# A change to a kernel

A Trainium2 kernel in Tile for eight cores. Each change is traced through the code before it is run; then its result is given, and at the end why.

## The inputs

From the reference program:

~~~python
D_MODEL = 1024
BATCH = 1
SEQ = 512
DEPTH = 2
GRID_W = 64
CTX_LEN = 256
N_MIXERS = 3
EPS = 1e-6
POOL_WINDOWS = (2, 4, 8, 16)
POOL_GROUPS = 4
POOL_GW = D_MODEL // POOL_GROUPS
HEAD_DIM = 128
N_HEADS = D_MODEL // HEAD_DIM
N_KV_HEADS = N_HEADS // 2
QKV_WIDTH = (N_HEADS + 2 * N_KV_HEADS) * HEAD_DIM
ROPE_BASE = 10000.0
Q_BLOCK = 128
CHUNK = 128
GMLP_HALF = 2 * D_MODEL
GMLP_GROUPS = 8
GMLP_GW = GMLP_HALF // GMLP_GROUPS
D_FF = 4 * D_MODEL
kernel_name = "hybrid_pool_gqa_gmlp_dit_block"
_drawn_inputs = setup_float32
def setup_float32(seed: int = 0) -> dict:
    key = jax.random.key(0)
    ks = jax.random.split(key, 24)
    f32 = jnp.float32
    D = D_MODEL
    nP, nA, nG = n_layers_of(0), n_layers_of(1), n_layers_of(2)
    def nrm(k, shape, s):
        return jax.random.normal(k, shape, f32) * s
    return {
        "x": nrm(ks[0], (BATCH, SEQ, D), 1.0),
        "c": nrm(ks[1], (BATCH, D), 1.0),
        "ctx": nrm(ks[2], (BATCH, CTX_LEN, D), 1.0),
        "c_ctx": nrm(ks[3], (D,), 1.0),
        "ada_w": nrm(ks[4], (DEPTH, D, 6 * D), 0.5 * D ** -0.5),
        "ada_b": nrm(ks[5], (DEPTH, 6 * D), 0.02),
        "norm_g": 1.0 + nrm(ks[6], (DEPTH, 2, D), 0.02),
        "mlp_w1": nrm(ks[7], (DEPTH, D, D_FF), D ** -0.5),
        "mlp_w2": nrm(ks[8], (DEPTH, D_FF, D), D_FF ** -0.5),
        "pool_w": nrm(ks[9], (nP, POOL_GROUPS, POOL_GW, POOL_GW), POOL_GW ** -0.5),
        "pool_scale": 1.0 + nrm(ks[10], (nP, D), 0.02),
        "attn_w_qkv": nrm(ks[11], (nA, D, QKV_WIDTH), D ** -0.5),
        "attn_w_o": nrm(ks[12], (nA, N_HEADS * HEAD_DIM, D), (N_HEADS * HEAD_DIM) ** -0.5),
        "attn_q_g": 1.0 + nrm(ks[13], (nA, HEAD_DIM), 0.02),
        "attn_k_g": 1.0 + nrm(ks[14], (nA, HEAD_DIM), 0.02),
        "gm_w_in": nrm(ks[15], (nG, D, 2 * GMLP_HALF), D ** -0.5),
        "gm_ln_g": 1.0 + nrm(ks[16], (nG, GMLP_HALF), 0.02),
        "gm_ln_b": nrm(ks[17], (nG, GMLP_HALF), 0.02),
        "gm_ws": nrm(ks[18], (nG, GMLP_GROUPS, CHUNK, CHUNK), CHUNK ** -0.5),
        "gm_bs": nrm(ks[19], (nG, GMLP_GROUPS, CHUNK), 0.02),
        "gm_w_out": nrm(ks[20], (nG, GMLP_HALF, D), GMLP_HALF ** -0.5),
        "final_g": 1.0 + nrm(ks[21], (D,), 0.02),
    }
def setup_float32(seed=0):
    import zlib
    import numpy as np
    out = dict(_drawn_inputs(seed))
    spreads = {}
    factors = {'ctx': 5.938,
     'norm_g': 4.136,
     'pool_scale': 8.0,
     'attn_q_g': 26.809,
     'attn_k_g': 28.134,
     'final_g': 7.471}
    for name, (base, spread) in spreads.items():
        noise = np.random.default_rng([zlib.crc32(name.encode()), seed]).standard_normal(out[name].shape)
        drawn = base * np.exp(spread * noise) if base else spread * noise
        out[name] = __import__('jax').numpy.asarray(drawn.astype(out[name].dtype))
    for name, factor in factors.items():
        out[name] = (out[name] * factor).astype(out[name].dtype)
    return out
def setup_inputs():
    return {k: jnp.asarray(v).astype(jnp.bfloat16) for k, v in setup_float32(0).items()}
~~~

## The kernel

This version passes the check below.

~~~python
import numpy as np
import concourse.bass as bass
from concourse import mybir
from concourse.expressions import smax, smin
from concourse.masks import make_identity
F32 = mybir.dt.float32
BF16 = mybir.dt.bfloat16
F16 = mybir.dt.float16
ALU = mybir.AluOpType
ACT = mybir.ActivationFunctionType
AX = mybir.AxisListType
EPS = 1e-6
SEMS = 30
WINDOWS = (2, 4, 8, 16)
def input_shard_spec():
    X = ("core_a", "core_b", "hbm")
    return {
        "ada_w": (None, None, X),
        "ada_b": (None, X),
        "mlp_w1": (None, None, X),
        "mlp_w2": (None, X, None),
        "attn_w_o": (None, X, None),
    }
def pool_table():
    tab = np.zeros((8, 128, 5, 96), np.float32)
    for core in range(8):
        for length, own, halo, row0, col0 in ((512, 64, 80, 0, 0), (256, 32, 48, 80, 64)):
            start = min(max(own * core - 8, 0), length - halo)
            for i in range(own):
                pos = own * core + i
                for g, win in enumerate(WINDOWS):
                    lo, hi = max(pos - win // 2, 0), min(pos + win - win // 2, length)
                    tab[core, row0 + lo - start : row0 + hi - start, g, col0 + i] = 1.0 / (hi - lo)
                    tab[core, row0 + pos - start, g, col0 + i] -= 1.0
                tab[core, row0 + pos - start, 4, col0 + i] = 1.0
    return tab.astype(np.float16).reshape(8 * 128, 5 * 96)
def rope_table():
    pos = np.arange(512).reshape(8, 2, 32).transpose(1, 0, 2).reshape(-1)
    inv = 10000.0 ** (-np.arange(0, 64, 2, dtype=np.float64) / 64)
    ang_r, ang_c = inv[:, None] * (pos // 64)[None], inv[:, None] * (pos % 64)[None]
    cos = np.concatenate([np.cos(ang_r)] * 2 + [np.cos(ang_c)] * 2)
    sin = np.concatenate([np.sin(ang_r)] * 2 + [np.sin(ang_c)] * 2)
    rot = np.zeros((128, 128))
    for base in (0, 64):
        for i in range(32):
            rot[base + 32 + i, base + i] = -1.0
            rot[base + i, base + 32 + i] = 1.0
    return np.concatenate([cos, sin, rot], 1).astype(np.float16)
def kernel(tc, ins, outs):
    nc = tc.nc
    out = outs[0]
    ptab_d = nc.inline_tensor(pool_table(), name="pool_table")
    rtab_d = nc.inline_tensor(rope_table(), name="rope_table")
    with (
        tc.sbuf_pool(name="const", bufs=1) as cp,
        tc.sbuf_pool(name="work", bufs=1) as wp,
        tc.sbuf_pool(name="rot", bufs=2) as rp,
        tc.psum_pool(name="ps", bufs=4) as pp,
        tc.psum_pool(name="ps2", bufs=2) as pp2,
    ):
        VAR = (0, 0, 1)
        def psum(name):
            return pp.tile([128, 512], F32, name=name, tag="one")
        def psum2(name):
            return pp2.tile([128, 2, 512], F32, name=name, tag="two")
        def kt(ps, n):
            return ps[:, 0 : 8 * n].rearrange("p (k t) -> p k t", k=8)
        def const(shape, dt, name, tag=None):
            return cp.tile(shape, dt, name=name, **({"tag": tag} if tag else {}))
        mods = [const([128, 48, 2], F32, f"mods{l}") for l in range(2)]
        m_all = [const([128, 8, 8, 16], F16, f"m0_all{s}") for s in range(2)]
        m_all += [const([128, 8, 8, 32], F16, f"m0_all{s}") for s in (2, 3)]
        m1_all = [const([128, 8, 8, 16], F16, f"m1_all{t}") for t in range(4)]
        a_all = [const([128, 8, 8, 32], F16, f"a_all{s}") for s in range(3)]
        rcv = [const([128, 8, 256], BF16, f"rcv{s}") for s in range(3)]
        rcvo = [const([128, 8, 128], BF16, f"rcvo{t}") for t in range(4)]
        rcv1 = [const([128, 8, 128], BF16, f"rcv1{t}") for t in range(3)]
        rcv1 += [const([128, 8, 64], BF16, f"rcv13{h}") for h in range(2)]
        fin = const([112, 8, 1024], BF16, "fin")
        finv = [fin[32 * t : 32 * t + 16] for t in range(4)]
        shared = [t[:] for t in (*mods, *m_all, *m1_all, *a_all, *rcv, *rcvo, *rcv1)] + finv
        adaw = [const([128, 8, 768], BF16, f"adaw{l}", f"aw{l}") for l in range(2)]
        w1 = [const([128, 8, 512], BF16, "w1_0", "wa")]
        w2 = [const([128, 4, 1024], BF16, "w2_0", "wb")]
        wo = const([128, 1024], BF16, "wo")
        rtab = const([128, 1152], F16, "rtab")
        poolw = const([128, 4, 2, 256], BF16, "poolw")
        idb = const([128, 128], BF16, "idb")
        idh = const([128, 128], F16, "idh")
        ones = const([128, 128], BF16, "ones")
        ones_h = const([128, 128], BF16, "ones_h")
        epst = const([128, 1], F32, "epst")
        S1 = const([16, 128], BF16, "S1")
        S2 = const([52, 128], BF16, "S2")
        S3 = const([10, 128], BF16, "S3")
        xt = const([128, 1024], BF16, "xt")
        ptab = const([128, 5, 96], F16, "ptab")
        def rsqrt_eps(dst, src):
            nc.scalar.activation(dst, src, ACT.Ln, bias=epst[:])
            nc.scalar.activation(dst, dst, ACT.Exp, scale=-0.5)
        with (
            tc.collective(replica_groups=[list(range(8))], shared_outs=shared, sems=SEMS) as cc,
            tc.manual_schedule(),
        ):
            sems = list(cc.sems)
            def bcast(dst, src, **kw):
                sem = sems.pop(0)
                inc = cc.remote_dma_broadcast_einops(dst, src, remote_sem=sem, **kw)
                return lambda full: cc.wait_inc(sem, inc, acquire=[full])
            def gather(dst, src):
                bcast(dst[:].rearrange("p r k t -> p r (k t)"), src[:].rearrange("p k t -> p (k t)"),
                      repeat="R p f -> S p R f")(dst[:])
            def scatter(dst, src):
                bcast(dst[:], src[:].rearrange("p s d t -> p s (d t)"), rearrange="R p S f -> S p R f")(dst[:])
            def gate(t):
                nc.gpsimd.memset(t, 0.0)
            vecsrc = lambda ap: ap.rearrange("(a b) -> a b", b=128)
            adasrc = [ins["ada_w"][l, :, :].rearrange("(k p) n -> p k n", p=128) for l in range(2)]
            nc.scalar.dma_start(out=S1[0:8, :], in_=vecsrc(ins["c"][0, :]))
            nc.scalar.dma_start(out=S1[8:16, :], in_=vecsrc(ins["c_ctx"][:]))
            nc.scalar.preload_act_table_set("natural_log_exp_and_others")
            for kk in range(3):
                nc.sync.dma_start(out=adaw[0][:, 2 * kk : 2 * kk + 2, :], in_=adasrc[0][:, 2 * kk : 2 * kk + 2, :])
            nc.scalar.dma_start(out=S2[0:12, :], in_=ins["ada_b"][:, :].rearrange("l (a b) -> (l a) b", b=128))
            nc.vector.memset(epst[:], EPS)
            nc.vector.memset(ones[:], 1.0 / 1024)
            nc.vector.memset(ones_h[:], 1.0 / 128)
            make_identity(nc, idb[:])
            nc.vector.tensor_copy(idh[:], idb[:])
            pid = nc.gpsimd.partition_id()
            s_lat = smin(smax(pid * 64 - 8, 0), 432)
            s_ctx = smin(smax(pid * 32 - 8, 0), 208)
            nc.gpsimd.dma_start(out=xt[0:80, :], in_=ins["x"][0, bass.ds(s_lat, 80), :])
            nc.gpsimd.dma_start(out=xt[80:128, :], in_=ins["ctx"][0, bass.ds(s_ctx, 48), :])
            nc.gpsimd.dma_start(out=adaw[0][:, 6:8, :], in_=adasrc[0][:, 6:8, :])
            nc.gpsimd.dma_start(out=ptab[:].rearrange("p a b -> p (a b)"), in_=ptab_d[bass.ds(pid * 128, 128), :])
            nc.gpsimd.dma_start(out=poolw[:], in_=ins["pool_w"][0, :, :, :].rearrange("g (k p) d -> p g k d", p=128))
            pc = pp.tile([128, 16], BF16, name="pc", tag="one")
            nc.tensor.transpose(pc[:], S1[:], idb[0:16, 0:16])
            cv = const([128, 16], F32, "cv")
            nc.vector.tensor_copy(cv[:], pc[:])
            ex = wp.tile([128, 16], F32, name="ex")
            nc.scalar.activation(ex[:], cv[:], ACT.Exp, scale=-1.0)
            nc.scalar.dma_start(out=S2[12:44, :], in_=ins["norm_g"][:, :, :].rearrange("l i (a b) -> (l i a) b", b=128))
            nc.scalar.dma_start(out=S2[44:52, :], in_=vecsrc(ins["pool_scale"][0, :]))
            nc.vector.tensor_scalar(ex[:], ex[:], 1.0, None, ALU.add)
            nc.vector.reciprocal(ex[:], ex[:])
            sil = wp.tile([128, 16], F32, name="sil")
            nc.vector.tensor_tensor(sil[:], cv[:], ex[:], ALU.mult)
            s4 = const([128, 8, 4], BF16, "s4")
            silv = sil[:].rearrange("p (v k) -> p k v", v=2)
            nc.vector.tensor_copy(s4[:, :, 0:2], silv)
            nc.vector.tensor_tensor(s4[:, :, 2:4], silv, s4[:, :, 0:2], ALU.subtract)
            def ada_mm(l, ps, pieces):
                for q in pieces:
                    for j in range(6):
                        for k in (2 * q, 2 * q + 1):
                            nc.tensor.matmul(
                                ps[:, 24 * q + 4 * j : 24 * q + 4 * j + 4],
                                adaw[l][:, k, 128 * j : 128 * j + 128], s4[:, k, :],
                                start=k == 2 * q, stop=k == 2 * q + 1,
                            )
            def ada_out(l, ps):
                tmp = wp.tile([128, 6, 2], F32, name=f"mt{l}")
                nc.vector.tensor_reduce(
                    tmp[:], ps[:, 0:96].rearrange("p (q j h v) -> p j v q h", q=4, j=6, h=2), AX.XY, ALU.add
                )
                md = const([128, 6, 2], F32, f"md{l}")
                nc.vector.tensor_tensor(
                    md[:], tmp[:], vec[:, 6 * l : 6 * l + 6].unsqueeze(2).broadcast_to((128, 6, 2)), ALU.add
                )
                bcast(
                    mods[l][:].rearrange("p (r j) v -> p r (j v)", r=8), md[:].rearrange("p j v -> p (j v)"),
                    repeat="R p f -> S p R f",
                )(mods[l][:])
            pa0 = psum("pa0")
            ada_mm(0, pa0, (0, 1, 2))
            scr = wp.tile([128, 1024], BF16, name="scr")
            ssx = wp.tile([128, 1], F32, name="ssx")
            nc.scalar.activation(scr[:], xt[:], ACT.Square, scale=1.0 / 32, accum_out=ssx[:])
            rx = wp.tile([128, 1], F32, name="rx")
            rsqrt_eps(rx[:], ssx[:])
            vec = const([128, 52], F32, "vec")
            normg = lambda l, i: vec[:, 12 + 16 * l + 8 * i : 20 + 16 * l + 8 * i]
            psc = vec[:, 44:52]
            vec3 = const([128, 10], F32, "vec3")
            qg, kg, fg = vec3[:, 0:1], vec3[:, 1:2], vec3[:, 2:10]
            pv = pp.tile([128, 52], BF16, name="pv", tag="one")
            nc.tensor.transpose(pv[:], S2[:], idb[0:52, 0:52])
            nc.vector.tensor_copy(vec[:], pv[:])
            ada_mm(0, pa0, (3,))
            ada_out(0, pa0)
            gate(w1[0][0:1, 0, 0:1])
            nc.sync.dma_start(out=w1[0][:], in_=ins["mlp_w1"][0, :, :].rearrange("(k p) n -> p k n", p=128))
            xn = wp.tile([128, 1024], F16, name="xn")
            nc.vector.tensor_scalar(xn[:], xt[:], rx[:], None, ALU.mult)
            pxT = psum2("pxT")
            for k in range(8):
                nc.tensor.matmul(
                    pxT[:, k // 4, 96 * (k % 4) : 96 * (k % 4) + 96],
                    xt[:, 128 * k : 128 * k + 128], ptab[:, 4, :], start=True, stop=True,
                )
            xT = const([128, 8, 96], F32, "xT")
            nc.scalar.activation(
                xT[:].rearrange("p (a b) t -> p a b t", a=2),
                pxT[:, :, 0:384].rearrange("p a (b t) -> p a b t", t=96), ACT.Copy,
            )
            ppT = psum2("ppT")
            for k in range(8):
                nc.tensor.matmul(
                    ppT[:, k // 4, 96 * (k % 4) : 96 * (k % 4) + 96],
                    xn[:, 128 * k : 128 * k + 128], ptab[:, k // 2, :], start=True, stop=True,
                )
            def warm(n, w=512):
                ps = psum("warm")
                for _ in range(n):
                    nc.tensor.matmul(ps[:, 0:w], idb[:], xn[:, 0:w], start=True, stop=True)
            warm(3, 256)
            def chunk(l, q):
                return mods[l][:, 8 * q : 8 * q + 8, :]
            def gscale(l, i, q, name):
                t = const([128, 8, 2], F32, name)
                nc.vector.scalar_tensor_tensor(
                    t[:], chunk(l, q), 1.0, normg(l, i).unsqueeze(2).broadcast_to((128, 8, 2)), ALU.add, ALU.mult
                )
                return t
            def ch(sc, var, n):
                return sc[:, :, var : var + 1].broadcast_to((128, 8, n))
            def vmul(dst, a, b):
                nc.vector.tensor_tensor(dst, a, b, ALU.mult)
            def vadd(dst, a, b):
                nc.vector.tensor_tensor(dst, a, b, ALU.add)
            class Chain:
                def __init__(self, n, var, name, G, h_prev, A, B, dst, h=None):
                    self.n, self.var, self.name, self.G, self.h_prev = n, var, name, G, h_prev
                    self.A, self.B, self.dst = A, B, dst
                    self.h = h if h is not None else const([128, 8, n], F32, f"h{name}")[:]
                def residual(self, ps):
                    n = self.n
                    vmul(self.h, kt(ps, n), ch(self.G, self.var, n))
                    vadd(self.h, self.h, self.h_prev)
                    self.sq = rp.tile([128, 8, n], BF16, name="sq", tag=f"sq{n}")
                    nc.scalar.activation(self.sq[:], self.h, ACT.Square)
                    self.u = rp.tile([128, 8, n], F32, name="u", tag=f"u{n}")
                    vmul(self.u[:], self.h, ch(self.A, self.var, n))
                def stat(self):
                    n = self.n
                    ps = psum(f"ss{self.name}")
                    for k in range(8):
                        nc.tensor.matmul(ps[:, 0:n], ones[:], self.sq[:, k, :], start=k == 0, stop=k == 7)
                    self.rs = rp.tile([128, n], F32, name="rs", tag=f"rs{n}")
                    rsqrt_eps(self.rs[:], ps[:, 0:n])
                def finish(self):
                    n = self.n
                    m = rp.tile([128, 8, n], F16, name="m", tag=f"m{n}")
                    vmul(self.u[:], self.u[:], self.rs[:].unsqueeze(1).broadcast_to((128, 8, n)))
                    vadd(m[:], self.u[:], ch(self.B, self.var, n))
                    gather(self.dst, m)
            def reduce_pe(buf, name, n):
                ps = psum(f"red{name}")
                for r in range(8):
                    nc.tensor.matmul(ps[:, 0 : 8 * n], idb[:], buf[:, r, :], start=r == 0, stop=r == 7)
                return ps
            A0 = gscale(0, 0, 1, "A0")
            Gp = const([128, 8, 2], F32, "Gp")
            ppv = ppT[:, :, 0:384].rearrange("p a (b t) -> p a b t", t=96)
            pT = [None] * 4
            py = [None] * 4
            PART = ((0, 16, 0), (16, 32, 0), (32, 64, 0), (64, 96, 1))
            def pool_scale(s):
                lo, hi, var = PART[s]
                pT[s] = wp.tile([128, 8, hi - lo], F16, name=f"pT{s}")
                vmul(
                    pT[s][:].rearrange("p (a b) t -> p a b t", a=2), ppv[:, :, :, lo:hi],
                    A0[:, :, var : var + 1].rearrange("p (a b) t -> p a b t", a=2).broadcast_to((128, 2, 4, hi - lo)),
                )
            def pool_mm(s):
                n = PART[s][1] - PART[s][0]
                py[s] = psum(f"py{s}")
                for dt in range(8):
                    for k in range(2):
                        nc.tensor.matmul(
                            py[s][:, n * dt : n * dt + n],
                            poolw[:, dt // 2, k, 128 * (dt % 2) : 128 * (dt % 2) + 128],
                            pT[s][:, 2 * (dt // 2) + k, :], start=k == 0, stop=k == 1,
                        )
            pool_scale(0)
            pool_mm(0)
            pool_scale(1)
            pool_mm(1)
            vmul(Gp[:], chunk(0, 2), psc.unsqueeze(2).broadcast_to((128, 8, 2)))
            A1 = gscale(0, 1, 4, "A1")
            h1 = [const([128, 8, 32], F32, f"h0{s}") for s in range(3)]
            h1p = [h1[0][:, :, 0:16], h1[0][:, :, 16:32], h1[1][:], h1[2][:]]
            c0 = [
                Chain(hi - lo, var, f"0{s}", Gp, xT[:, :, lo:hi], A1, chunk(0, 3), m_all[s], h1p[s])
                for s, (lo, hi, var) in enumerate(PART)
            ]
            warm(3, 256)
            c0[0].residual(py[0])
            c0[0].stat()
            warm(2)
            pool_scale(2)
            c0[1].residual(py[1])
            c0[0].finish()
            c0[1].stat()
            c0[1].finish()
            for lo, hi in ((0, 512), (512, 1024)):
                gate(w2[0][0:1, 0, lo : lo + 1])
                nc.sync.dma_start(
                    out=w2[0][:, :, lo:hi], in_=ins["mlp_w2"][0, :, lo:hi].rearrange("(k p) n -> p k n", p=128)
                )
            def ada1_load(lo, hi):
                gate(adaw[1][0:1, lo, 0:1])
                nc.sync.dma_start(out=adaw[1][:, lo:hi, :], in_=adasrc[1][:, lo:hi, :])
            ada1_load(0, 4)
            pool_mm(2)
            warm(2)
            pa1 = psum2("pa1")
            pa1v = pa1[:, 0, :]
            c0[2].residual(py[2])
            def start2():
                c0[2].stat()
                pool_scale(3)
                c0[2].finish()
            def start3():
                c0[3].stat()
                c0[3].finish()
                ada1_load(4, 8)
            wqkv = const([128, 8, 3, 128], BF16, "wqkv", "aw0")
            def late_loads():
                kv = pid // 2
                wsrc = ins["attn_w_qkv"][0, :, :].rearrange("(k p) n -> p k n", p=128)
                nc.gpsimd.dma_start(out=wqkv[:, :, 0, :], in_=wsrc[:, :, bass.ds(pid * 128, 128)])
                nc.gpsimd.dma_start(out=wqkv[:, :, 1, :], in_=wsrc[:, :, bass.ds(kv * 128 + 1024, 128)])
                nc.gpsimd.dma_start(out=wqkv[:, :, 2, :], in_=wsrc[:, :, bass.ds(kv * 128 + 1536, 128)])
                gate(rtab[0:1, 0:1])
                nc.sync.dma_start(out=rtab[:], in_=rtab_d[:, :])
                nc.sync.dma_start(out=S3[0:1, :], in_=ins["attn_q_g"][:, :])
                nc.sync.dma_start(out=S3[1:2, :], in_=ins["attn_k_g"][:, :])
                nc.sync.dma_start(out=S3[2:10, :], in_=vecsrc(ins["final_g"][:]))
            def p1_half(u, z, hook):
                for g in range(2):
                    ps = psum("pz")
                    for i in range(2):
                        f = 2 * g + i
                        for k in range(8):
                            nc.tensor.matmul(
                                ps[:, 128 * i : 128 * i + 128].rearrange("p (r t) -> p r t", r=8),
                                w1[0][:, k, 128 * f : 128 * f + 128], m_all[u][:, :, k, :],
                                start=k == 0, stop=k == 7,
                            )
                    r = rp.tile([128, 256], F32, name="relu", tag="t2")
                    nc.scalar.activation(r[:], ps[:, 0:256], ACT.Relu)
                    for i in range(2):
                        rv = r[:, 128 * i : 128 * i + 128].rearrange("p (r t) -> p r t", r=8)
                        vmul(
                            z[:, 2 * g + i].rearrange("p (r t) -> p r t", r=8)[:, :, 16 * u : 16 * u + 16], rv, rv
                        )
                    if g == 0:
                        hook()
            def mlp0(s, hooks):
                z = rp.tile([128, 4, 256], BF16, name="z", tag="z")
                if s == 0:
                    p1_half(0, z, start2)
                    pool_mm(3)
                    c0[3].residual(py[3])
                    p1_half(1, z, lambda: None)
                    start3()
                for f in range(4 if s else 0):
                    ps = psum("pz")
                    pvw = ps[:, 0:256].rearrange("p (r t) -> p r t", r=8)
                    for k in range(8):
                        nc.tensor.matmul(
                            pvw, w1[0][:, k, 128 * f : 128 * f + 128], m_all[s + 1][:, :, k, :],
                            start=k == 0, stop=k == 7,
                        )
                    r = rp.tile([128, 256], F32, name="relu", tag="t2")
                    nc.scalar.activation(r[:], ps[:, 0:256], ACT.Relu)
                    vmul(z[:, f], r[:], r[:])
                    hooks.get(("f", f), lambda: None)()
                part = rp.tile([128, 8, 8, 32], BF16, name="part", tag="part")
                for dt in range(8):
                    ps = psum("po")
                    for f in range(4):
                        nc.tensor.matmul(
                            ps[:, 0:256], w2[0][:, f, 128 * dt : 128 * dt + 128], z[:, f],
                            start=f == 0, stop=f == 3,
                        )
                    copy_to(part[:, :, dt, :], ps, dt)
                    hooks.get(("d", dt), lambda: None)()
                scatter(rcv[s], part)
            def copy_to(dst, ps, i):
                src = ps[:, 0:256].rearrange("p (r t) -> p r t", r=8)
                if i % 2:
                    nc.vector.tensor_copy(dst, src)
                else:
                    nc.scalar.activation(dst, src, ACT.Copy)
            c1 = [None] * 3
            AB = {}
            def ada1_tail():
                ada_mm(1, pa1v, (0, 1, 2, 3))
                ada_out(1, pa1v)
            def ada1_scales():
                AB[2] = gscale(1, 0, 1, "A2")
                AB[3] = gscale(1, 1, 4, "A3")
                for s in range(3):
                    c1[s] = Chain(32, VAR[s], f"1{s}", chunk(0, 5), h1[s][:], AB[2], chunk(1, 0), a_all[s])
            rotm, cosm = [], []
            fdiag = const([128, 8, 128], BF16, "fdiag")
            def fdiags(lo, hi):
                for k in range(lo, hi):
                    nc.vector.tensor_scalar(fdiag[:, k, :], idb[:], fg[:, k : k + 1], None, ALU.mult)
            def rope_consts():
                pg = pp.tile([128, 10], BF16, name="pg", tag="one")
                nc.tensor.transpose(pg[:], S3[:], idb[0:10, 0:10])
                nc.vector.tensor_copy(vec3[:], pg[:])
                for i, g in enumerate((qg, kg)):
                    gs = const([128, 1], F32, f"gs{i}")
                    nc.vector.tensor_scalar(gs[:], g, 128.0 ** -0.5 if i == 0 else 1.0, None, ALU.mult)
                    rm = const([128, 128], F16, f"rm{i}")
                    nc.vector.tensor_scalar(rm[:], rtab[:, 1024:1152], gs[:], None, ALU.mult)
                    cm = const([128, 512], F16, f"cm{i}")
                    nc.vector.tensor_scalar(cm[:], rtab[:, 0:512], gs[:], None, ALU.mult)
                    rotm.append(rm)
                    cosm.append(cm)
            def load1():
                gate(wo[0:1, 0:1])
                nc.sync.dma_start(out=wo[:], in_=ins["attn_w_o"][0, :, :])
            mlp0(0, {})
            mlp0(1, {
                ("f", 1): lambda: (ada1_tail(), late_loads()),
                ("f", 2): ada1_scales,
                ("f", 3): lambda: c1[0].residual(reduce_pe(rcv[0], "00", 32)),
                ("d", 2): lambda: c1[0].stat(),
                ("d", 3): lambda: c1[0].finish(),
            })
            load1()
            mlp0(2, {
                ("f", 2): rope_consts,
                ("f", 3): lambda: c1[1].residual(reduce_pe(rcv[1], "01", 32)),
                ("d", 2): lambda: c1[1].stat(),
                ("d", 3): lambda: c1[1].finish(),
                ("d", 4): lambda: fdiags(0, 4),
                ("d", 5): lambda: fdiags(4, 8),
            })
            w1.append(const([128, 8, 512], BF16, "w1_1", "wa"))
            w2.append(const([128, 4, 1024], BF16, "w2_1", "wb"))
            gate(w1[1][0:1, 0, 0:1])
            nc.sync.dma_start(out=w1[1][:], in_=ins["mlp_w1"][1, :, :].rearrange("(k p) n -> p k n", p=128))
            qT = [const([128, 256], F16, f"qT{s}") for s in range(2)]
            kT = const([128, 768], F16, "kT")
            V = const([128, 6, 128], BF16, "V")
            def project(ps, s, c):
                for k in range(8):
                    nc.tensor.matmul(
                        ps[:, 0:256].rearrange("p (r t) -> p r t", r=8), wqkv[:, k, c, :], a_all[s][:, :, k, :],
                        start=k == 0, stop=k == 7,
                    )
            def square(ps):
                sq = rp.tile([128, 256], BF16, name="hsq", tag="hsq")
                nc.scalar.activation(sq[:], ps[:, 0:256], ACT.Square)
                return sq
            def head_stat(sq):
                ss = psum("hs")
                nc.tensor.matmul(ss[:, 0:256], ones_h[:], sq[:], start=True, stop=True)
                rs = rp.tile([128, 256], F32, name="hrs", tag="hrs")
                rsqrt_eps(rs[:], ss[:, 0:256])
                return rs
            def normed(ps, rs):
                xh = rp.tile([128, 256], F16, name="xh", tag="xh")
                vmul(xh[:], ps[:, 0:256], rs[:])
                return xh
            def rope_mm(i, s, xh):
                pr = psum("pr")
                nc.tensor.matmul(pr[:, 0:256], rotm[i][:], xh[:], start=True, stop=True)
                t1 = rp.tile([128, 256], F32, name="t1", tag="t1")
                nc.gpsimd.tensor_mul(t1[:], xh[:], cosm[i][:, 256 * s : 256 * s + 256])
                return pr, t1
            def rope_add(i, s, prt, dst):
                pr, t1 = prt
                t2 = rp.tile([128, 256], F32, name="t2", tag="t2")
                vmul(t2[:], pr[:, 0:256], rtab[:, 512 + 256 * s : 768 + 256 * s])
                three = lambda t: t.rearrange("p (r u t) -> p r u t", r=8, u=2)
                if i:
                    vadd(dst, t1[:], t2[:])
                else:
                    vadd(dst.rearrange("p (u r t) -> p r u t", r=8, u=2), three(t1[:]), three(t2[:]))
            def rope(i, s, xh, dst):
                rope_add(i, s, rope_mm(i, s, xh), dst)
            def v_copy(ps):
                vT = rp.tile([128, 256], BF16, name="vT", tag="vT")
                nc.scalar.activation(vT[:], ps[:, 0:256], ACT.Copy)
                return vT
            def v_trans(s, vT):
                pt = pp.tile([128, 2, 128], BF16, name="ptv", tag="one")
                for i in range(2):
                    nc.tensor.transpose(pt[:, i, :], vT[:, 128 * i : 128 * i + 128], idb[:])
                nc.scalar.activation(V[:, 2 * s : 2 * s + 2, :], pt[:], ACT.Copy)
            pj = [psum2(f"pj{s}") for s in range(2)]
            pk = [pj[s][:, 0, :] for s in range(2)]
            pq = [pj[s][:, 1, :] for s in range(2)]
            pvs = [None] * 3
            def project_v(s):
                pvs[s] = psum(f"pvs{s}")
                project(pvs[s], s, 2)
                return v_copy(pvs[s])
            kd = lambda s: kT[:, 256 * s : 256 * s + 256]
            project(pk[0], 0, 1)
            project(pq[0], 0, 0)
            sqk = square(pk[0])
            sqq = square(pq[0])
            vT0 = project_v(0)
            rk = head_stat(sqk)
            xk = normed(pk[0], rk)
            rq = head_stat(sqq)
            c1[2].residual(reduce_pe(rcv[2], "02", 32))
            project(pk[1], 1, 1)
            krot = rope_mm(1, 0, xk)
            v_trans(0, vT0)
            c1[2].stat()
            rope_add(1, 0, krot, kd(0))
            xq0 = normed(pq[0], rq)
            project(pq[1], 1, 0)
            c1[2].finish()
            gate(w2[1][0:1, 0, 0:1])
            nc.sync.dma_start(out=w2[1][:], in_=ins["mlp_w2"][1, :, :].rearrange("(k p) n -> p k n", p=128))
            sqk = square(pk[1])
            sqq = square(pq[1])
            vT1 = project_v(1)
            rk = head_stat(sqk)
            xk = normed(pk[1], rk)
            qrot = rope_mm(0, 0, xq0)
            rq = head_stat(sqq)
            rope_add(0, 0, qrot, qT[0][:])
            rope(1, 1, xk, kd(1))
            xq = normed(pq[1], rq)
            v_trans(1, vT1)
            def scores(t, sc, parts):
                for lo, hi in parts:
                    nc.tensor.matmul(
                        sc[:, lo:hi], qT[t // 2][:, 128 * (t % 2) : 128 * (t % 2) + 128], kT[:, lo:hi],
                        start=True, stop=True,
                    )
            def sctile():
                return psum2("sc")[:].rearrange("p a b -> p (a b)")
            def rowmax(dst, src):
                nc.vector.tensor_reduce(dst, src, AX.X, ALU.max, negate=True)
            sc = [None] * 4
            pkc = psum("pkc")
            project(pkc, 2, 1)
            sqk = square(pkc)
            for t in range(2):
                sc[t] = sctile()
                scores(t, sc[t], ((0, 512),))
            nm2c = rp.tile([128, 2], F32, name="nm2c", tag="nm2c")
            rowmax(nm2c[:, 0:1], sc[0][:, 0:512])
            rk = head_stat(sqk)
            nc.vector.scalar_tensor_tensor(kd(2), pkc[:, 0:256], kg, rk[:], ALU.mult, ALU.mult)
            vT2 = project_v(2)
            v_trans(2, vT2)
            def late_max(t, parts):
                scores(t, sc[t], parts)
                return negmax(t)
            def negmax(t):
                nm = rp.tile([128, 1], F32, name="nm", tag="nm")
                rowmax(nm[:], sc[t][:, 0:768])
                return nm[:]
            def late_scores(t):
                sc[t] = sctile()
                scores(t, sc[t], ((0, 512), (512, 768)))
            def exps(t, nm):
                p = rp.tile([128, 768], F16, name="p")
                sm = rp.tile([128, 1], F32, name="sm")
                nc.scalar.activation(p[:], sc[t][:, 0:768], ACT.Exp, bias=nm, accum_out=sm[:])
                return p, sm
            def diag(sm):
                rsm = rp.tile([128, 1], F32, name="rsm")
                nc.vector.reciprocal(rsm[:], sm[:])
                D = rp.tile([128, 128], F16, name="D")
                nc.vector.tensor_scalar(D[:], idh[:], rsm[:], None, ALU.mult)
                return D
            def trans(p, D, act=False):
                pTs = rp.tile([128, 6, 128], BF16, name="pTs")
                for half in range(2):
                    pt = psum("ptr")
                    for i in range(3):
                        kk = 3 * half + i
                        nc.tensor.matmul(
                            pt[:, 128 * i : 128 * i + 128], p[:, 128 * kk : 128 * kk + 128], D[:],
                            start=True, stop=True,
                        )
                    dst = pTs[:, 3 * half : 3 * half + 3].rearrange("p a b -> p (a b)")
                    if half and not act:
                        nc.vector.tensor_copy(dst, pt[:, 0:384])
                    else:
                        nc.scalar.activation(dst, pt[:, 0:384], ACT.Copy)
                return pTs
            def attend(t, pTs):
                po = psum("poT")
                for kk in range(6):
                    nc.tensor.matmul(po[:, 0:128], V[:, kk], pTs[:, kk], start=kk == 0, stop=kk == 5)
                oT = rp.tile([128, 128], BF16, name="oT", tag="oT")
                nc.scalar.activation(oT[:], po[:, 0:128], ACT.Copy)
                return oT
            def copy_half(dst, ps, eng):
                n = dst.shape[2]
                src = ps.rearrange("p (d r t) -> p r d t", d=n, r=8)
                if eng:
                    nc.vector.tensor_copy(dst, src)
                else:
                    nc.scalar.activation(dst, src, ACT.Copy)
            def out_proj(t, oT):
                part = rp.tile([128, 8, 8, 16], BF16, name="parto", tag="parto")
                for half in range(2):
                    ps = psum("pw")
                    for i in range(4):
                        dt = 4 * half + i
                        nc.tensor.matmul(
                            ps[:, 128 * i : 128 * i + 128], wo[:, 128 * dt : 128 * dt + 128], oT[:],
                            start=True, stop=True,
                        )
                    copy_half(part[:, :, 4 * half : 4 * half + 4, :], ps[:], half)
                scatter(rcvo[t], part)
            def phase1(t, hooks):
                z = rp.tile([128, 4, 128], BF16, name="z1", tag="z1")
                for g in range(2):
                    ps = psum("pz1")
                    for i in range(2):
                        f = 2 * g + i
                        pvw = ps[:, 128 * i : 128 * i + 128].rearrange("p (r t) -> p r t", r=8)
                        for k in range(8):
                            nc.tensor.matmul(
                                pvw, w1[1][:, k, 128 * f : 128 * f + 128], m1_all[t][:, :, k, :],
                                start=k == 0, stop=k == 7,
                            )
                    r = rp.tile([128, 256], F32, name="relu", tag="t2")
                    nc.scalar.activation(r[:], ps[:, 0:256], ACT.Relu)
                    vmul(z[:, 2 * g : 2 * g + 2].rearrange("p a b -> p (a b)"), r[:], r[:])
                    for fn in hooks[g]:
                        fn()
                return z
            def phase2(t, z, hooks=((), ())):
                if t < 3:
                    part = rp.tile([128, 8, 8, 16], BF16, name="parto", tag="parto")
                for half in range(2):
                    ps = psum("po1")
                    for i in range(4):
                        dt = 4 * half + i
                        for f in range(4):
                            nc.tensor.matmul(
                                ps[:, 128 * i : 128 * i + 128], w2[1][:, f, 128 * dt : 128 * dt + 128], z[:, f],
                                start=f == 0, stop=f == 3,
                            )
                    if t < 3:
                        copy_half(part[:, :, 4 * half : 4 * half + 4, :], ps[:], half)
                    else:
                        ph = rp.tile([128, 8, 4, 16], BF16, name="parth", tag="parth")
                        copy_half(ph[:, :, 0:2, :], ps[:, 0:256], 0)
                        copy_half(ph[:, :, 2:4, :], ps[:, 256:512], 1)
                        scatter(rcv1[3 + half], ph)
                    if t < 3 and half:
                        scatter(rcv1[t], part)
                    for fn in hooks[half]:
                        fn()
            class Last:
                def __init__(self, t):
                    self.t = t
                def reduce(self):
                    self.red = reduce_pe(rcv1[self.t], f"1{self.t}", 16)
                def half(self, h):
                    if h == 0:
                        self.h = rp.tile([128, 8, 16], BF16, name="h4b", tag="h4b")
                        self.sq = rp.tile([128, 8, 16], BF16, name="sq", tag="sq16")
                        self.pot = []
                    red = psum2("red13")[:, 0, 0:64]
                    for r in range(8):
                        nc.tensor.matmul(red, idb[:], rcv1[3 + h][:, r, :], start=r == 0, stop=r == 7)
                    sl = slice(4 * h, 4 * h + 4)
                    hf = rp.tile([128, 4, 16], F32, name="h4h", tag="h4h")
                    vmul(
                        hf[:], red.rearrange("p (k t) -> p k t", k=4),
                        chunk(1, 5)[:, sl, 0:1].broadcast_to((128, 4, 16)),
                    )
                    vadd(self.h[:, sl, :], hf[:], c2[3].h[:, sl, :])
                    nc.scalar.activation(self.sq[:, sl, :], self.h[:, sl, :], ACT.Square)
                    if h == 0:
                        self.turn(0)
                def turn(self, i):
                    self.pot.append(psum(f"pot{i}"))
                    for k in range(4):
                        nc.tensor.matmul(
                            self.pot[i][0:16, 128 * k : 128 * k + 128],
                            self.h[:, 4 * i + k, :], fdiag[:, 4 * i + k, :], start=True, stop=True,
                        )
                def residual(self):
                    hf = rp.tile([128, 8, 16], F32, name="h4", tag="h4")
                    vmul(hf[:], kt(self.red, 16), ch(chunk(1, 5), 0, 16))
                    self.h = rp.tile([128, 8, 16], BF16, name="h4b", tag="h4b")
                    vadd(self.h[:], hf[:], c2[self.t].h)
                    self.sq = rp.tile([128, 8, 16], BF16, name="sq", tag="sq16")
                    nc.scalar.activation(self.sq[:], self.h[:], ACT.Square)
                def stat(self):
                    ps = psum2("ssf")[0:16, 0, :]
                    if self.t < 3:
                        self.pot = []
                        self.turn(0)
                    for k in range(8):
                        nc.tensor.matmul(ps[:, 0:1], self.sq[:, k, :], ones[:, 0:1], start=k == 0, stop=k == 7)
                    self.turn(1)
                    rs = rp.tile([16, 1], F32, name="rsf", tag="rsf")
                    nc.scalar.activation(rs[:], ps[:, 0:1], ACT.Ln, bias=epst[0:16])
                    nc.scalar.activation(rs[:], rs[:], ACT.Exp, scale=-0.5)
                    self.rs = rs
                def store(self):
                    t = self.t
                    ot = ots[32 * t : 32 * t + 16]
                    nc.vector.tensor_scalar(ot[:, 0:512], self.pot[0][0:16, :], self.rs[:], None, ALU.mult)
                    nc.scalar.activation(ot[:, 512:1024], self.pot[1][0:16, :], ACT.Copy, scale=self.rs[:])
                    dst = out[0, :, :].rearrange("(r s p) f -> s p r f", s=4, p=16)[t]
                    if t < 3:
                        bcast(finv[t], ot, repeat="R p f -> S p R f")(finv[t])
                        nc.sync.dma_start(out=dst, in_=finv[t])
                    else:
                        for lo, eng in ((0, nc.sync), (512, nc.scalar)):
                            part = finv[3][:, :, lo : lo + 512]
                            bcast(part, ot[:, lo : lo + 512], repeat="R p f -> S p R f")(part)
                            eng.dma_start(out=dst[:, :, lo : lo + 512], in_=part)
            ots = const([112, 1024], BF16, "ots")
            c2 = [
                Chain(
                    16, 0, f"2{t}", chunk(1, 2), c1[t // 2].h[:, :, 16 * (t % 2) : 16 * (t % 2) + 16],
                    AB[3], chunk(1, 3), m1_all[t],
                )
                for t in range(4)
            ]
            last = [Last(t) for t in range(4)]
            red = lambda t: c2[t].residual(reduce_pe(rcvo[t], f"o{t}", 16))
            p = [None] * 4
            D = [None] * 4
            scores(0, sc[0], ((512, 768),))
            rowmax(nm2c[:, 1:2], sc[0][:, 512:768])
            nm0t = rp.tile([128, 1], F32, name="nm", tag="nm")
            nc.vector.tensor_tensor(nm0t[:], nm2c[:, 0:1], nm2c[:, 1:2], ALU.min)
            nm0 = nm0t[:]
            nm1 = late_max(1, ((512, 768),))
            prt = rope_mm(0, 1, xq)
            warm(8)
            p[0] = exps(0, nm0)
            D[0] = diag(p[0][1])
            p[1] = exps(1, nm1)
            D[1] = diag(p[1][1])
            pt0 = trans(p[0][0], D[0])
            rope_add(0, 1, prt, qT[1][:])
            o0 = attend(0, pt0)
            pt1 = trans(p[1][0], D[1])
            out_proj(0, o0)
            late_scores(2)
            nm2 = negmax(2)
            o1 = attend(1, pt1)
            out_proj(1, o1)
            late_scores(3)
            p[2] = exps(2, nm2)
            red(0)
            warm(5, 256)
            D[2] = diag(p[2][1])
            c2[0].stat()
            c2[0].finish()
            pt2 = trans(p[2][0], D[2], act=True)
            red(1)
            o2 = attend(2, pt2)
            nm3 = negmax(3)
            p[3] = exps(3, nm3)
            D[3] = diag(p[3][1])
            late = {}
            def tile2():
                out_proj(2, o2)
                c2[1].stat()
                c2[1].finish()
            def tile3():
                late["p3"] = trans(p[3][0], D[3])
            z0 = phase1(0, ([tile2], [tile3]))
            def tile3b():
                o3 = attend(3, late["p3"])
                red(2)
                out_proj(3, o3)
            phase2(0, z0, ([tile3b], [c2[2].stat, c2[2].finish]))
            z1 = phase1(1, ([], []))
            red(3)
            z2 = phase1(2, ([c2[3].stat, c2[3].finish], [last[0].reduce, last[0].residual]))
            phase2(1, z1, ([], [last[0].stat, last[0].store]))
            z3 = phase1(3, ([], []))
            phase2(2, z2, ([last[1].reduce, last[1].residual], [last[1].stat, last[1].store]))
            phase2(3, z3, ([last[2].reduce, last[2].residual], [last[2].stat]))
            last[3].half(0)
            last[2].store()
            last[3].half(1)
            last[3].stat()
            last[3].store()
~~~

## The check

Each version is built for the chip and then run in the instruction-level simulator with its race detector on. The run must end, and the outputs must be finite and agree with the reference within bounds. A version can fail by a data race, a semaphore race, a deadlock, NaN or inf, wrong values, a read of memory that it has not written, or a refusal by the build. The simulator fills memory that was never written with NaN and refuses most reads of bytes that still belong to an earlier tile. Tile gives a tile its slot at its first write; tiles of one tag take their slots in the order in which the code first writes them, while other ready work may be reordered; a deadlock over slots is found when the kernel is built. The race detector takes semaphore waits and drains, with what follows from them, as order. Queue order serves between TensorE's matmuls and transposes, except in the row-tile case below; on another engine it does not order a compute instruction's write after an earlier compute instruction's read, whatever the distance. It also counts as data races, when nothing orders them, two engines on one PSUM bank and 32-partition quadrant, reads included; two matmuls from different row tiles of one tiling mode into one bank and quadrant; and two Pool instructions in which different Q7 cores both read or both write the same 16 partitions, the cores being counted from each operand's start partition. A wait on an engine's compute instruction covers its earlier compute instructions. Most reads of SBUF or PSUM bytes last written under another tensor's name are refused, padding included.

## Change 1, to the kernel above

~~~diff
--- before.py
+++ after.py
@@ -670,9 +670,8 @@
                     self.red = reduce_pe(rcv1[self.t], f"1{self.t}", 16)
                 def half(self, h):
                     if h == 0:
-                        self.h = rp.tile([128, 8, 16], BF16, name="h4b", tag="h4b")
-                        self.sq = rp.tile([128, 8, 16], BF16, name="sq", tag="sq16")
-                        self.pot = []
+                        self.h, self.sq = hs3
+                        self.ssp, self.pot2 = psum2("ssf")[:, 0, :], psum("pot")
                     red = psum2("red13")[:, 0, 0:64]
                     for r in range(8):
                         nc.tensor.matmul(red, idb[:], rcv1[3 + h][:, r, :], start=r == 0, stop=r == 7)
@@ -682,10 +681,32 @@
                         hf[:], red.rearrange("p (k t) -> p k t", k=4),
                         chunk(1, 5)[:, sl, 0:1].broadcast_to((128, 4, 16)),
                     )
-                    vadd(self.h[:, sl, :], hf[:], c2[3].h[:, sl, :])
-                    nc.scalar.activation(self.sq[:, sl, :], self.h[:, sl, :], ACT.Square)
-                    if h == 0:
-                        self.turn(0)
+                    vadd(self.h[:, sl, 0:16], hf[:], c2[3].h[:, sl, :])
+                    nc.scalar.activation(self.sq[:, sl, 0:16], self.h[:, sl, 0:16], ACT.Square)
+                    q = 32 * h
+                    for k in range(4 * h, 4 * h + 4):
+                        nc.tensor.matmul(
+                            self.pot2[q : q + 32, 128 * (k % 4) : 128 * (k % 4) + 128], self.h[:, k, :],
+                            fdiag[:, k, :], start=True, stop=True, tile_position=(0, q),
+                        )
+                    for k in range(4 * h, 4 * h + 4):
+                        for q in (0, 32):
+                            nc.tensor.matmul(
+                                self.ssp[q : q + 32, 0:1], self.sq[:, k, :], ones[:, 0:1],
+                                start=k == 0, stop=k == 7, tile_position=(0, q),
+                            )
+                def finish(self):
+                    rs = rp.tile([64, 1], F32, name="rsg", tag="rsg")
+                    nc.scalar.activation(rs[:], self.ssp[0:64, 0:1], ACT.Ln, bias=epst[0:64])
+                    nc.scalar.activation(rs[:], rs[:], ACT.Exp, scale=-0.5)
+                    ot = ots[0:64, 0:512]
+                    nc.vector.tensor_scalar(ot[:, 0:256], self.pot2[0:64, 0:256], rs[:], None, ALU.mult)
+                    nc.scalar.activation(ot[:, 256:512], self.pot2[0:64, 256:512], ACT.Copy, scale=rs[:])
+                    dst = out[0, :, :].rearrange("(r s p) f -> s p r f", s=4, p=16)[3]
+                    for q, eng in ((0, nc.sync), (32, nc.scalar)):
+                        part = finv[3][:, :, 16 * q : 16 * q + 512]
+                        bcast(part, ot[q : q + 16], repeat="R p f -> S p R f")(part)
+                        eng.dma_start(out=dst[:, :, 16 * q : 16 * q + 512], in_=part)
                 def turn(self, i):
                     self.pot.append(psum(f"pot{i}"))
                     for k in range(4):
@@ -702,9 +723,8 @@
                     nc.scalar.activation(self.sq[:], self.h[:], ACT.Square)
                 def stat(self):
                     ps = psum2("ssf")[0:16, 0, :]
-                    if self.t < 3:
-                        self.pot = []
-                        self.turn(0)
+                    self.pot = []
+                    self.turn(0)
                     for k in range(8):
                         nc.tensor.matmul(ps[:, 0:1], self.sq[:, k, :], ones[:, 0:1], start=k == 0, stop=k == 7)
                     self.turn(1)
@@ -718,15 +738,12 @@
                     nc.vector.tensor_scalar(ot[:, 0:512], self.pot[0][0:16, :], self.rs[:], None, ALU.mult)
                     nc.scalar.activation(ot[:, 512:1024], self.pot[1][0:16, :], ACT.Copy, scale=self.rs[:])
                     dst = out[0, :, :].rearrange("(r s p) f -> s p r f", s=4, p=16)[t]
-                    if t < 3:
-                        bcast(finv[t], ot, repeat="R p f -> S p R f")(finv[t])
-                        nc.sync.dma_start(out=dst, in_=finv[t])
-                    else:
-                        for lo, eng in ((0, nc.sync), (512, nc.scalar)):
-                            part = finv[3][:, :, lo : lo + 512]
-                            bcast(part, ot[:, lo : lo + 512], repeat="R p f -> S p R f")(part)
-                            eng.dma_start(out=dst[:, :, lo : lo + 512], in_=part)
-            ots = const([112, 1024], BF16, "ots")
+                    bcast(finv[t], ot, repeat="R p f -> S p R f")(finv[t])
+                    nc.sync.dma_start(out=dst, in_=finv[t])
+            hs3 = [const([128, 8, 32], BF16, f"hs3{i}") for i in range(2)]
+            for t in hs3:
+                nc.gpsimd.memset(t[:], 0.0)
+            ots = const([80, 1024], BF16, "ots")
             c2 = [
                 Chain(
                     16, 0, f"2{t}", chunk(1, 2), c1[t // 2].h[:, :, 16 * (t % 2) : 16 * (t % 2) + 16],
@@ -792,8 +809,7 @@
             z3 = phase1(3, ([], []))
             phase2(2, z2, ([last[1].reduce, last[1].residual], [last[1].stat, last[1].store]))
             phase2(3, z3, ([last[2].reduce, last[2].residual], [last[2].stat]))
+            last[2].store()
             last[3].half(0)
-            last[2].store()
             last[3].half(1)
-            last[3].stat()
-            last[3].store()
+            last[3].finish()
~~~

### Trace

1. Hunks, in order.
 - `half`, h == 0: `self.h, self.sq = hs3` replaces two rotating tiles (tags `h4b`, `sq16`). `self.ssp` is bank 0 of a `two` tile and `self.pot2` a `one` tile.
 - `half`, tail: writes go to columns 0:16. Matmuls of 32 columns land at partitions 0:32 or 32:64 with `tile_position=(0, q)`, and the sums of squares enter `ssp` in both quadrants.
 - `finish` is new: `rsg` [64, 1], `ots[0:64, 0:512]`, two broadcasts into `finv[3]`, two stores.
 - `stat` and `store` lose their t == 3 branches.
 - `hs3` is added with two Pool memsets; `ots` shrinks from 112 to 80 rows.
 - The end runs `last[2].store()`, `half(0)`, `half(1)`, `finish()`.

2. Names. `half` reads `hs3`, which is defined after the class but before any call. `for t in hs3` rebinds `t` at kernel level; the functions there take `t` as a parameter, and `red` is a lambda with its own `t`. In `half`, `q = 32 * h` serves the `pot2` loop, and the later `for q in (0, 32)` starts only after it. `self.pot = []` is now unconditional, and `stat` is called only for t = 0, 1, 2. These names are consistent.

3. Padding of `h` and `sq`. Each matmul takes `self.h[:, k, :]`, all 32 columns, while `vadd(self.h[:, sl, 0:16], ...)` fills 16. Who writes 16:32? `nc.gpsimd.memset(t[:], 0.0)` covers [128, 8, 32] under the same tile, well before `half(0)`. The later Vector and Scalar writes overlap the memset, so Tile records write-after-write and read-after-write edges with Pool. The two memsets target different tiles from partition 0, so each Q7 core keeps its own 16 partitions.

4. Loops, h = 0: q = 0, k = 0, 1, 2, 3. The stationary operand is [128, 32], the moving `fdiag[:, k, :]` is [128, 128], and the output is `pot2[0:32, 128*k : 128*k+128]`. Then `ssp[0:32, 0:1]` and `ssp[32:64, 0:1]` take k = 0..3 alternately, start at k = 0. h = 1: q = 32, k = 4..7, columns 128*(k % 4), so k = 4 goes to 0:128 and k = 7 to 384:512 of `pot2[32:64]`. `ssp` takes k = 4..7 with stop at 7. Rows 0:16 hold features 0:512 and rows 32:48 hold features 512:1024 of the same 16 tokens.

5. Does the start of one `ssp` group clear the other's bits? Order is q = 0 start, q = 32 start, q = 0 add, q = 32 add. The Trainium skill's PSUM page states that the clear reaches the bank times the 32-partition quadrants that the matmul writes. These are different quadrants, so both chains keep their bits. Nothing else starts in the `ssp` bank between halves: `red13` of h = 1 is another tile. In `pot2` every matmul starts and nothing accumulates; clearing touches bits and not data.

6. Row tiles. All these matmuls contract 128 partitions at row position 0 and differ only in column tile. The collision rule concerns different row tiles in one bank and quadrant, so it does not apply. Column position q equals the output's start partition (0 or 32), which the skill's TensorE page requires.

7. Slots of tag `two` (2). First writes are: `ssf` of t = 2, `red13` of h = 0, `ssp`, `red13` of h = 1. Although `ssp` is named first, its first matmul follows `red13`. The second `red13` needs the first one's slot, freed by `vmul(hf[:], red...)` of half 0, which does not depend on half 1. No cycle. Tag `one` (4): `pot0` and `pot1` of t = 2 are freed by `last[2].store()`, now ahead of `pot2`; `half` and `finish` ask for no other `one` tile. No cycle there either.

8. Reads in `finish`. `ssp[0:64, 0:1]` is written in all 64 rows; padded rows are 0, so Ln(0 + 1e-6) then Exp(-0.5 x) gives about 1000, finite, times zero rows of `pot2`. Rows 0:16 and 32:48 both hold the mean over 1024 features, since `ones` is 1/1024. `pot2[0:64, 0:512]` is fully written by step 4. Scalar operands `rs[:]` and `epst[0:64]` start at partition 0 and match 64 rows.

9. Bank conflict? `nc.vector.tensor_scalar(ot[:, 0:256], self.pot2[0:64, 0:256], ...)` and `nc.scalar.activation(ot[:, 256:512], self.pot2[0:64, 256:512], ...)` read one bank on two engines, and two reads count as a collision. Formerly these were separate tiles `pot[0]` and `pot[1]`. Here both accesses are in one tensor, `pot2`, and Tile serializes any same-bank pair of two engines within a tensor, so a semaphore orders them. That costs time only.

10. Reuse of `ots`. Tiles 0 and 1 were sent from `ots[0:16]` and `ots[32:48]`; `finish` overwrites `ots[0:64, 0:512]`. Could a send still be reading? The overlap of rows is explicit, so the new write waits. Tile 2 uses `ots[64:80]`, the last rows of the 80.

11. Delivery. q = 0 sends `ot[0:16]`, 512 wide, into `finv[3][:, :, 0:512]`; q = 32 sends `ot[32:48]` into 512:1024. Destination partitions are 96:112, while the sources are now 0:16 and 32:48; formerly they coincided. The printed lines hold no rule tying the two sides, and the Trainium skill does not say; both sides take partitions from dim 0. Every byte of `finv[3]` is filled before its store acquires it, and the two output halves are disjoint.

12. Semaphores: t = 3 popped two before and pops two now, so the 30 still suffice, in the same order on all cores. Moving `last[2].store()` ahead of `half(0)` makes no cycle: the `rcv1[3]` and `rcv1[4]` scatters were issued in `phase2(3)`, and each core sends tile 2 before waiting on it.

13. Space: `hs3` adds 2 x 512 = 1024 bytes and `rsg` a few bytes twice; `ots` stays 2048 per partition. Summing: shared tiles 78592; weights, tables, `xt` and identities 54208; remaining large constants 22016; small constants about 830; `work` about 5890; `rot` 2 x 22720 = 45440 plus about 320. The total is near 207300, and near 208400 after the change, under about 208 KiB.

14. Weighing: no fault was followed to a failure. The riskiest new accesses are the two-engine read of `pot2`, closed by Tile's ordering of same-bank pairs within one tensor, and the overwrite of `ots[0:64]`, closed by the tile's access history. What is left open is whether the broadcast accepts differing partitions. The forecast is that the version passes.

Verdict before the run: it passes the check (chance of passing: 78 in 100).

### Result

The version passed the check.

## Why change 1 passed

A near version read memory that it had not written, or went out of bounds:

~~~text
concourse.bass_interp.WorkerFailure: Worker process crashed during simulation: 1 (exit code 1), 2 (exit code 1), 3 (exit code 1), 4 (exit code 1), 6 (exit code 1), 7 (exit code 1), 8 (exit code 1)
Worker 1 raised RuntimeError: Attempt to read data for psum tensor ssf_1974 (id: 142) accessed memory that's potentially conflicting with
- sc_1269 (line 65, id: 90)
(The other workers' errors are in this exception's `raised`, and on stderr.)
~~~

From that version to this one (the hunks that bear on the fault; one other is left out):

~~~diff
--- before.py
+++ after.py
@@ -671,6 +671,5 @@
                 def half(self, h):
                     if h == 0:
-                        self.h = rp.tile([128, 8, 16], BF16, name="h4b", tag="h4b")
-                        self.sq = rp.tile([128, 8, 16], BF16, name="sq", tag="sq16")
+                        self.h, self.sq = hs3
                         self.ssp, self.pot2 = psum2("ssf")[:, 0, :], psum("pot")
                     red = psum2("red13")[:, 0, 0:64]
@@ -683,10 +682,10 @@
                         chunk(1, 5)[:, sl, 0:1].broadcast_to((128, 4, 16)),
                     )
-                    vadd(self.h[:, sl, :], hf[:], c2[3].h[:, sl, :])
-                    nc.scalar.activation(self.sq[:, sl, :], self.h[:, sl, :], ACT.Square)
+                    vadd(self.h[:, sl, 0:16], hf[:], c2[3].h[:, sl, :])
+                    nc.scalar.activation(self.sq[:, sl, 0:16], self.h[:, sl, 0:16], ACT.Square)
                     q = 32 * h
                     for k in range(4 * h, 4 * h + 4):
                         nc.tensor.matmul(
-                            self.pot2[q : q + 16, 128 * (k % 4) : 128 * (k % 4) + 128], self.h[:, k, :],
+                            self.pot2[q : q + 32, 128 * (k % 4) : 128 * (k % 4) + 128], self.h[:, k, :],
                             fdiag[:, k, :], start=True, stop=True, tile_position=(0, q),
                         )
@@ -694,14 +693,14 @@
                         for q in (0, 32):
                             nc.tensor.matmul(
-                                self.ssp[q : q + 16, 0:1], self.sq[:, k, :], ones[:, 0:1],
+                                self.ssp[q : q + 32, 0:1], self.sq[:, k, :], ones[:, 0:1],
                                 start=k == 0, stop=k == 7, tile_position=(0, q),
                             )
                 def finish(self):
-                    rs = rp.tile([48, 1], F32, name="rsg", tag="rsg")
-                    nc.scalar.activation(rs[:], self.ssp[0:48, 0:1], ACT.Ln, bias=epst[0:48])
+                    rs = rp.tile([64, 1], F32, name="rsg", tag="rsg")
+                    nc.scalar.activation(rs[:], self.ssp[0:64, 0:1], ACT.Ln, bias=epst[0:64])
                     nc.scalar.activation(rs[:], rs[:], ACT.Exp, scale=-0.5)
-                    ot = ots[0:48, 0:512]
-                    nc.vector.tensor_scalar(ot[:, 0:256], self.pot2[0:48, 0:256], rs[:], None, ALU.mult)
-                    nc.scalar.activation(ot[:, 256:512], self.pot2[0:48, 256:512], ACT.Copy, scale=rs[:])
+                    ot = ots[0:64, 0:512]
+                    nc.vector.tensor_scalar(ot[:, 0:256], self.pot2[0:64, 0:256], rs[:], None, ALU.mult)
+                    nc.scalar.activation(ot[:, 256:512], self.pot2[0:64, 256:512], ACT.Copy, scale=rs[:])
                     dst = out[0, :, :].rearrange("(r s p) f -> s p r f", s=4, p=16)[3]
                     for q, eng in ((0, nc.sync), (32, nc.scalar)):
~~~

The easiest place to break is the set of PSUM rows that `finish` reads in one access across both quadrants. It reads `self.ssp[0:64, 0:1]` and `self.pot2[0:64, ...]`. Every one of those rows is written, because the matmuls take 32 stationary columns into `self.ssp[q : q + 32, 0:1]` and `self.pot2[q : q + 32, ...]` for q = 0 and 32. The padded columns 16:32 come from `nc.gpsimd.memset(t[:], 0.0)` on `hs3`, so those rows are finite.

The near version wrote `q : q + 16` from 16-column tiles and read `self.ssp[0:48, 0:1]`. Rows 16:32 were never written under `ssf`. Its message names exactly that: a read of `ssf_1974` met bytes last written as `sc_1269`, an earlier tile of tag `two`. The rule comes from the check: most reads of SBUF or PSUM bytes last written under another tensor's name are refused, padding included.

Both `ssp` chains share a bank, and a start clears written-bits only in the quadrants that its matmul writes (PSUM page), so neither chain breaks the other. The Vector and Scalar reads of `pot2` are in one tensor, which Tile serializes.

On a chip. No chip run of this version is shown, and a pass in the simulator leaves that open.

The trace in hindsight. Steps 3, 4 and 8 decided it: the memset fills the padding, 32-row outputs fill 0:32 and 32:64, and `finish` reads only those 64 rows. The near version failed on the rows these steps cover.

Step 7 holds when recounted: the first writes of tag `two` come in the order it lists, and two slots suffice.

Step 11's doubt about differing partitions is settled: sources at 0:16 and 32:48 into partitions 96:112 were accepted. Step 13's total rested on a rough sum; the build found the space.

To carry over. When one access is widened to span two 32-partition quadrants of a PSUM tile, check that every row between, padding included, is written under that tile's name, and that the padded operand columns were filled first.
